# A change to a kernel

A Trainium2 kernel in Tile. Each change is traced through the code before it is run; then its result is given, and at the end why.

## The inputs

From the reference program:

~~~python
D_MODEL = 1024
BATCH = 1
SEQ = 512
DEPTH = 1
GRID_W = 64
CTX_LEN = 256
D_MIX = D_MODEL
HEAD_DIM = 64
D_NA = D_MIX // 2
D_RW = D_MIX - D_NA
H_NA = D_NA // HEAD_DIM
H_RW = D_RW // HEAD_DIM
NA_KH = 8
NA_KW = 16
NA_CB = 16
NA_CBW = 2 * NA_CB
RW_LORA_W = 64
RW_LORA_A = 64
RW_LORA_G = 128
N_DIR = 2
D_RW_IN = 3 * D_RW + N_DIR * (RW_LORA_W + RW_LORA_A) + RW_LORA_G
D_IN = 3 * D_NA + D_RW_IN
MOE_GROUPS = 4
MOE_PER_GROUP = 8
N_EXPERTS = MOE_GROUPS * MOE_PER_GROUP
MOE_TOPK = 2
D_EXPERT = 512
ROPE_THETA = 10000.0
NORM_EPS = 1e-6
RW_LN_EPS = 64e-5
NEG = -1e30
kernel_name = 'hymba_natten_rwkv7_hmoe_dit_block'
_drawn_inputs = setup_inputs
def setup_inputs(seed: int = 0) -> dict:
    key = jax.random.key(seed)
    ks = iter(jax.random.split(key, 40))
    f32 = jnp.float32
    nrm = lambda shape, s: jax.random.normal(next(ks), shape, f32) * s
    L, D = DEPTH, D_MODEL
    w0_base = jnp.tile(-6.0 + 5.0 * jnp.linspace(0.0, 1.0, HEAD_DIM, dtype=f32) ** 0.9, H_RW)
    return {
        'x': nrm((BATCH, SEQ, D), 1.0),
        'c': nrm((BATCH, D), 1.0),
        'ctx': nrm((BATCH, CTX_LEN, D), 1.0),
        'c_ctx': nrm((D,), 1.0),
        'w_mod': nrm((L, D, 6 * D), 0.5 * D ** -0.5),
        'b_mod': nrm((L, 6 * D), 0.02),
        'norm1_g': 1.0 + nrm((L, D), 0.02),
        'norm2_g': 1.0 + nrm((L, D), 0.02),
        'w_in': nrm((L, D, D_IN), D ** -0.5),
        'na_q_g': 1.0 + nrm((L, HEAD_DIM), 0.02),
        'na_k_g': 1.0 + nrm((L, HEAD_DIM), 0.02),
        'na_rpb': nrm((L, H_NA, 2 * NA_KH - 1, 2 * NA_KW - 1), 0.2),
        'rw_mu_prev': 0.5 * jax.random.uniform(next(ks), (L, D_RW_IN), f32),
        'rw_mu_next': 0.5 * jax.random.uniform(next(ks), (L, D_RW_IN), f32),
        'rw_w0': w0_base + nrm((L, N_DIR, D_RW), 0.1),
        'rw_w_up': nrm((L, N_DIR, RW_LORA_W, D_RW), 0.1),
        'rw_a0': nrm((L, N_DIR, D_RW), 0.1),
        'rw_a_up': nrm((L, N_DIR, RW_LORA_A, D_RW), RW_LORA_A ** -0.5),
        'rw_g_up': nrm((L, RW_LORA_G, D_RW), RW_LORA_G ** -0.5),
        'rw_k_k': 0.85 + nrm((L, D_RW), 0.02),
        'rw_k_a': 1.0 + nrm((L, D_RW), 0.02),
        'rw_r_k': nrm((L, H_RW, HEAD_DIM), 0.1),
        'rw_ln_g': 1.0 + nrm((L, D_RW), 0.02),
        'rw_ln_b': nrm((L, D_RW), 0.02),
        'w_out': nrm((L, D_MIX, D), D_MIX ** -0.5),
        'moe_wg': nrm((L, D, MOE_GROUPS), D ** -0.5),
        'moe_bg': nrm((L, MOE_GROUPS), 0.01),
        'moe_we': nrm((L, MOE_GROUPS, D, MOE_PER_GROUP), D ** -0.5),
        'moe_be': nrm((L, MOE_GROUPS, MOE_PER_GROUP), 0.01),
        'moe_w1': nrm((L, N_EXPERTS, D, D_EXPERT), D ** -0.5),
        'moe_w3': nrm((L, N_EXPERTS, D, D_EXPERT), D ** -0.5),
        'moe_w2': nrm((L, N_EXPERTS, D_EXPERT, D), D_EXPERT ** -0.5),
    }
def setup_inputs(seed=0):
    import zlib
    import numpy as np
    out = dict(_drawn_inputs(seed))
    spreads = {}
    factors = {'b_mod': 2.728,
     'norm1_g': 7.693,
     'norm2_g': 12.977,
     'na_q_g': 8.0,
     'na_k_g': 22.587,
     'na_rpb': 21.734,
     'rw_w_up': 4.942,
     'rw_a0': 8.0,
     'rw_k_k': 200.0,
     'rw_k_a': 200.0,
     'rw_ln_g': 200.0,
     'rw_ln_b': 200.0,
     'moe_bg': 33.839,
     'moe_be': 38.545}
    for name, (base, spread) in spreads.items():
        noise = np.random.default_rng([zlib.crc32(name.encode()), seed]).standard_normal(out[name].shape)
        drawn = base * np.exp(spread * noise) if base else spread * noise
        out[name] = __import__('jax').numpy.asarray(drawn.astype(out[name].dtype))
    for name, factor in factors.items():
        out[name] = (out[name] * factor).astype(out[name].dtype)
    return out
~~~

## The kernel

This version passes the check below. Parts that the changes do not touch are left out, as marked.

~~~python
import numpy as np
from contextlib import ExitStack
import concourse.bass as bass
import concourse.tile as tile
from concourse import mybir
from concourse._compat import with_exitstack
F32 = mybir.dt.float32
F32R = mybir.dt.float32r
I32 = mybir.dt.int32
BF16 = mybir.dt.bfloat16
AF = mybir.ActivationFunctionType
ALU = mybir.AluOpType
# ... lines 13 to 16 left out
KT = 8
SEQ = 512
CTX = 256
TOK = SEQ + CTX
# ... lines 21 to 50 left out
def rope_pack():
# ... lines 52 to 57 left out
    for ax in range(2):
        for hf in range(2):
            out[0, ax, hf] = cos[:, ax].T
# ... lines 61 to 66 stand in the diff
    cs = np.clip(np.arange(64) - 8, 0, 48)
# ... lines 68 to 74 stand in the diff
        dr = np.broadcast_to(kr[None] - qr[:, None] + 7, ok.shape)
        dc = np.clip(kc[None] - qc[:, None], -15, 15) + 15
# ... lines 77 to 87 left out
def layout(i):
# ... lines 89 to 106 left out
    rk = np.asarray(i['rw_r_k'][0])
# ... lines 108 to 130 left out
    o['w1'] = np.asarray(i['moe_w1'][0])
# ... lines 132 to 144 stand in the diff
        s.dbg = dbg or {}
        s.strict, s.filler, s.early, s.PO, s.fin = False, None, False, None, {}
# ... lines 147 to 149 left out
    def mm(s, out, l, r, start=True, stop=True):
        i = s.nc.tensor.matmul(out, l, r, start=start, stop=stop)
        return s.tc.keep_in_program_order(i) if s.strict else i
# ... lines 153 to 162 left out
    def ps(s, shape=(128, 512), tag='g', name='pg'):
        pool, bufs = s.banks[tag]
        return pool.tile(list(shape), F32, name=name, tag=tag, bufs=bufs)
    def psum_pool(s, name, **tags):
        es = ExitStack()
        pool = es.enter_context(s.tc.tile_pool(name=name, bufs=1, space=PSUM, reuse_waits="tile"))
        for t, n in tags.items():
            s.banks[t] = (pool, n)
        return es
    def act(s, out, in_, f=AF.Copy, **k):
        return s.nc.scalar.activation(out, in_, f, **k)
# ... lines 174 to 177 left out
        for _ in range(3):
# ... lines 179 to 181 left out
    def split_mm(s, out, lh, ll, rh, rl, start, stop):
        s.mm(out, lh, rh, start, False)
        s.mm(out, lh, rl, False, False)
        s.mm(out, ll, rh, False, stop)
    def run(s):
        tc, nc, ctx = s.tc, s.nc, s.ctx
        L = s.L = ctx.enter_context(tc.tile_pool(name="keep", bufs=1, side="left"))
# ... lines 189 to 200 left out
        s.VD = dt([768, 512], F32, name="VDd")
# ... lines 202 to 206 left out
        s.gs = L.tile([128, 512], F32, name="gs")
        s.modv = L.tile([128, 16], F32, name="modv")
        s.gate = dt([2, 1024], F32, name="gated")
        s.small_params()
        A = ExitStack()
        s.PA = A.enter_context(tc.tile_pool(name="pa", bufs=1, side="left", reuse_waits="tile"))
        s.hth = [s.PA.tile([128, TOK], F32R, name=f"hth{k}") for k in range(KT)]
        s.htl = [s.PA.tile([128, TOK], F32R, name=f"htl{k}") for k in range(KT)]
        psa = s.psum_pool("psa", pr=3, sv=1)
        s.norm1()
# ... lines 217 to 225 stand in the diff
        nc.vector.tensor_tensor(s.mu0, prm[:, P_MU:P_MU + 15], prm[:, P_MU + 15:P_MU + 30], ALU.add)
        nc.vector.tensor_scalar(s.mu0, s.mu0, -1.0, 1.0, op0=ALU.mult, op1=ALU.add)
        s.qg = L.tile([128, 1], F32, name="qg")
        nc.vector.tensor_scalar(s.qg, prm[:, P_QG:P_QG + 1], 0.125, None, op0=ALU.mult)
        s.a0h = L.tile([128, 12], F32, name="a0h")
# ... lines 231 to 236 left out
        s.act(t, cc, AF.Tanh, scale=0.5)
        nc.vector.tensor_scalar(t, t, 0.5, 0.5, op0=ALU.mult, op1=ALU.add)
        nc.vector.tensor_tensor(s.scc[:, :, 0:2], t.rearrange("p (k m) -> p k m", m=2), cc.rearrange("p (k m) -> p k m", m=2), ALU.mult)
    def norm1(s):
        tc, nc = s.tc, s.nc
        with tc.tile_pool(name="p0", bufs=1, side="right", reuse_waits="tile") as P0:
            xs = []
            for i in range(6):
                xt = P0.tile([128, 1024], F32, name="xt", bufs=6)
# ... lines 246 to 274 left out
        pm = s.ps(tag='rm' if j % 2 else 'sv', name="pm")
        for kt in range(KT):
# ... lines 277 to 283 left out
        pc = s.ps((128, 8), tag='nt', name="pc")
# ... lines 285 to 294 left out
        pl, pcx = s.ps(tag='pr', name="ptl"), s.ps((128, 256), tag='ip', name="ptc")
# ... lines 296 to 300 left out
        hs = P0.tile([128, TOK], F32, name="hs", bufs=2)
# ... lines 302 to 309 left out
        hs = []
# ... lines 311 to 322 left out
            pt = s.ps((128, b - a), tag='ip', name="ip")
# ... lines 324 to 336 left out
        for pt, a, b in s.in_tile(nm):
# ... lines 338 to 341 left out
    def rwkv_prep(s):
        tc, nc, L, PA = s.tc, s.nc, s.L, s.PA
        with tc.tile_pool(name="pb", bufs=1, side="right", reuse_waits="tile") as PB:
# ... lines 345 to 349 left out
            for d in range(2):
# ... lines 351 to 353 left out
                s.th.append(t)
# ... lines 355 to 358 left out
            nc.gpsimd.memset(s.ND[:, 24:32, :], 0.0)
# ... lines 360 to 367 stand in the diff
                if p < 3:
# ... lines 369 to 381 left out
    def transposed(s, src, tag, name, tag2=None):
        p0, p1 = s.ps(tag=tag, name=name + "0"), s.ps((128, 256), tag=tag2 or tag, name=name + "1")
# ... lines 384 to 386 left out
    def rw_pair(s, p):
# ... lines 388 to 393 left out
        s.act(sq, k, AF.Square, scale=kkc)
        pn = s.ps((128, 12), tag='pr', name="pnk")
# ... lines 396 to 400 left out
        rex = PB.tile([128, 6, 128], F32, name="sq", bufs=2)
        s.act(rex.rearrange("p i (h f) -> p (i h) f", f=64), sn[:, 0:12, None].to_broadcast([128, 12, 64]))
        p0, p1 = s.transposed(rex.rearrange("p a b -> p (a b)"), 'pr', "pr")
# ... lines 404 to 415 left out
        p0, p1 = s.transposed(v, 'pr', "pv")
        s.act(vt[:, 0:4].rearrange("p a b -> p (a b)"), p0)
# ... lines 418 to 424 stand in the diff
        nc.vector.tensor_copy(s.bonus[:, :, 2 * p:2 * p + 2], pb.rearrange("p (a b) -> p a b", b=2))
        s.solve(p, NO)
    def rw_dir(s, p, d, k, r, kk, NO):
# ... lines 428 to 436 left out
        for hf in range(2):
            tk, c0 = slice(384 * hf, 384 * hf + 384), 6 * hf
            pq = s.ps((128, 384), tag='pr', name="psg")
# ... lines 440 to 445 left out
            pa = s.ps((128, 384), tag='pr', name="paf")
# ... lines 447 to 449 left out
            pe = s.ps((128, 390), tag='pr', name="pce")
# ... lines 451 to 485 left out
    def solve(s, p, NO):
# ... lines 487 to 489 left out
        T = PB.tile([128, 32, 32], F32, name="Tc")
# ... lines 491 to 567 left out
    def na_square(s, g, pts):
        PA = s.PA
        gain = s.prm[:, P_KG:P_KG + 1] if g == 'k' else s.qg
        nr = PA.tile([128, TOK], F32, name="nr", bufs=2)
        sq = PA.tile([128, TOK], F32, name="nx", bufs=2)
        for pt, a, b in pts:
# ... lines 574 to 580 left out
        nr, sq = t
        pn = s.ps((128, 12), tag='nt', name="pnn")
# ... lines 583 to 589 left out
    def na_norm(s, g, p, t):
        nc = s.nc
        nr, rex = t
        if g == 'k':
            p0, p1 = s.transposed(rex, 'nt', "pnt", 'rm')
            nc.vector.tensor_tensor(nr[:, 0:512], nr[:, 0:512], p0, ALU.mult)
            nc.vector.tensor_tensor(nr[:, 512:768], nr[:, 512:768], p1, ALU.mult)
            nc.sync.dma_start(s.KTd[p], nr)
            return 0.65
# ... lines 599 to 608 stand in the diff
            s.act(nr[:, a:b], pt)
        return nr
    def na_store(s, p, nr):
        nc, PA = s.nc, s.PA
        p0, p1 = s.transposed(nr, 'nt', "pnv", 'rm')
# ... lines 614 to 618 left out
    def na_qk(s, g, p):
# ... lines 620 to 624 left out
        nr = PA.tile([128, TOK], F32, name="nr", bufs=2)
        sq = PA.tile([128, TOK], F32, name="nx", bufs=2)
        for pt, a, b in pts:
            s.act(nr[:, a:b], pt, AF.Copy, scale=gain)
            s.act(sq[:, a:b], pt, AF.Square)
        pn = s.ps((128, 12), tag='nt', name="pnn")
# ... lines 631 to 636 left out
        rex = PA.tile([128, TOK], F32, name="nx", bufs=2)
        s.act(rex[:, 0:n].rearrange("p (b f) -> p b f", f=64), st[:, 0:nb, None].to_broadcast([128, nb, 64]))
        if g == 'k':
            p0, p1 = s.transposed(rex, 'nt', "pnt")
            nc.vector.tensor_tensor(nr[:, 0:512], nr[:, 0:512], p0, ALU.mult)
            nc.vector.tensor_tensor(nr[:, 512:768], nr[:, 512:768], p1, ALU.mult)
            nc.sync.dma_start(s.KTd[p], nr)
        else:
            p0 = s.ps(tag='nt', name="pnt0")
# ... lines 646 to 653 stand in the diff
        nr = PA.tile([128, TOK], F32, name="nr", bufs=2)
        for pt, a, b in s.in_tile(f'nv{p}'):
            s.act(nr[:, a:b], pt)
        p0, p1 = s.transposed(nr, 'nt', "pnv")
        vt = PA.tile([128, 6, 128], F32, name="nx", bufs=2)
        s.act(vt[:, 0:4].rearrange("p a b -> p (a b)"), p0)
        s.act(vt[:, 4:6].rearrange("p a b -> p (a b)"), p1)
        nc.sync.dma_start(s.NV[:, 128 * p:128 * p + 128].rearrange("(i t) f -> t i f", t=128), vt)
    def rest_mods(s, q):
        nc, PA = s.nc, s.PA
        wsrc = s.A['w_mod'].rearrange("(k p) n -> p k n", p=128)
        for j in range(2):
            c0 = 2048 + 1024 * q + 512 * j
            pm = s.ps(tag='rm', name="pm")
# ... lines 668 to 677 left out
                pc = s.ps((128, 4), tag='rm', name="pc")
# ... lines 679 to 683 left out
            else:
                row = PA.tile([1, 512], F32, name="nr", bufs=2)
                nc.sync.dma_start(row, s.A['b_mod'][2 + q, 512 * j:512 * j + 512][None])
                pr = s.ps((1, 512), tag='rm', name="pgt")
                s.mm(pr, s.cst[:, C_SEL:C_SEL + 1], mr)
                nc.vector.tensor_tensor(row, row, pr, ALU.add)
                nc.sync.dma_start(s.gate[q // 3:q // 3 + 1, 512 * j:512 * j + 512], row)
# ... lines 691 to 697 stand in the diff
        s.TTz = [PC.tile([128, 2, 4, 2, 64], F32, name=f"TTz{b}") for b in range(2)]
        for b in range(2):
            for t in (s.ARz[b], s.TTz[b]):
# ... lines 701 to 713 stand in the diff
        s.fill(PRE)
        for d in range(2):
            s.couple(0, d)
            s.turn(0, d)
# ... lines 718 to 766 stand in the diff
    def chunk(s, j, d):
        return (j + 8 if j < 4 else j - 4) if d == 0 else 11 - j
    def scan_load(s, j):
        nc, PC = s.nc, s.PC
        hs = [slice(64 * h, 64 * h + 64) for h in range(2)]
# ... lines 772 to 792 left out
                pg = s.ps(tag='sp', name="pgr")
# ... lines 794 to 798 left out
            pg = s.ps(tag='sp', name="pgr")
# ... lines 800 to 806 left out
        pt = s.ps(tag='sp', name="pkb")
# ... lines 808 to 813 left out
        s.pr = s.ps(tag='ch', name="pr")
# ... lines 815 to 817 left out
    def scan_step(s, j):
        nc, PC = s.nc, s.PC
        AR, TT, UV, KB, G, BK = s.st[j]
        lat = j >= 4
        cs = [s.chunk(j, d) for d in range(2)]
        S = s.S
        hs = [slice(64 * h, 64 * h + 64) for h in range(2)]
        col = lambda d, p: slice(256 * d + 64 * p, 256 * d + 64 * p + 64)
        f4 = lambda t: t.rearrange("k (d p v) -> k d p v", d=2, v=64)
        pr = s.pr
# ... lines 828 to 834 left out
        pu = s.ps(tag='ch', name="pu")
# ... lines 836 to 843 left out
        if j < 11:
# ... lines 845 to 847 left out
            pd = s.ps(tag='ch', name="pds")
# ... lines 849 to 854 left out
            if j:
                nc.vector.tensor_tensor(Sn, f4(pd), S, ALU.add)
                nc.vector.tensor_tensor(Sn, Sn, dc[:, :, :, None].to_broadcast(sh), ALU.mult)
            else:
                nc.vector.tensor_tensor(Sn, f4(pd), dc[:, :, :, None].to_broadcast(sh), ALU.mult)
            s.S = Sn
            s.couple(j + 1, 1)
# ... lines 862 to 868 stand in the diff
                        for d in range(2):
                            o = po[oh[d], 64 * (2 * p + h):64 * (2 * p + h) + 64]
                            if q == 0:
# ... lines 872 to 899 stand in the diff
    def finish_a(s, i):
        nc, PC = s.nc, s.PC
        o = s.oacc[:, i]
        g, V = s.fin[i]
        h8 = lambda t: t.rearrange("p (h v) -> p h v", v=64)
        st = PC.tile([128, 24], F32, name="fst", bufs=2)
        bc = lambda t: t[:, :, None].to_broadcast([128, 8, 64])
        nc.vector.tensor_reduce(st[:, 0:8], h8(o), AX.X, ALU.add)
        nc.vector.tensor_scalar(st[:, 0:8], st[:, 0:8], 1.0 / 64, None, op0=ALU.mult)
        nc.vector.tensor_tensor(h8(o), h8(o), bc(st[:, 0:8]), ALU.subtract)
        sq = PC.tile([128, 512], F32, name="fsq", bufs=1)
        s.act(sq, o, AF.Square)
        nc.vector.tensor_reduce(st[:, 8:16], h8(sq), AX.X, ALU.add)
        nc.vector.tensor_scalar(st[:, 8:16], st[:, 8:16], 1.0 / 64, LN_EPS, op0=ALU.mult, op1=ALU.add)
        s.rsqrt(st[:, 0:8], st[:, 8:16], st[:, 16:24])
        nc.vector.tensor_tensor(h8(o), h8(o), bc(st[:, 0:8]), ALU.mult)
        nc.vector.tensor_tensor(o, o, g, ALU.mult)
        nc.vector.tensor_tensor(o, o, V, ALU.add)
    def finish_b(s, i):
        nc = s.nc
        o = s.oacc[:, i]
        pt = s.ps(tag='sp', name="pft")
        for p in range(4):
# ... lines 923 to 930 stand in the diff
        s.bt = [PN.tile([128, 4, 256], F32, name=f"bt{b}") for b in range(4)]
        s.qz = [PN.tile([128, 2, 512], F32, name=f"qz{b}") for b in range(2)]
        for b in range(4):
            nc.gpsimd.memset(s.bt[b][:, 3], 0.0)
        for b in range(2):
            nc.gpsimd.memset(s.qz[b][0:64, 1], 0.0)
            nc.gpsimd.memset(s.qz[b][64:128, 0], 0.0)
        s.kp = [s.att_load(0)]
        s.V = {}
        for a in (0, 2, 1, 3, 5, 4, 6):
            s.V[a] = PN.tile([128, 512], F32, name=f"V{a}")
            nc.sync.dma_start(s.V[a], s.NV[0:512].rearrange("(r c) f -> r c f", c=64)[:, 8 * a:8 * a + 16])
            if a == 2:
                for b in range(2):
                    s.V[7 + b] = PN.tile([128, 512], F32, name=f"V{7 + b}")
                    nc.sync.dma_start(s.V[7 + b], s.NV[512 + 128 * b:640 + 128 * b])
# ... lines 947 to 956 left out
    def attention(s):
        S, PT, po = {}, {}, {}
# ... lines 959 to 965 stand in the diff
            for h in range(2):
                if 0 <= u < 16:
                    s.att_turn(u, h, S, PT)
                    yield 0.45
# ... lines 970 to 975 left out
    def att_score(s, u, h, S):
        nc, PN = s.nc, s.PN
        p, cb = divmod(u, 4)
# ... lines 979 to 981 left out
        sc = s.ps(tag='ip', name="psc")
# ... lines 983 to 995 left out
        s.act(t, t, AF.Copy, scale=m[:, 3:4])
    def att_turn(s, u, h, S, PT):
        pt = s.ps(tag='nt', name="ppt")
# ... lines 999 to 1002 left out
    def att_out(s, u, PT, po):
        nc = s.nc
        p, cb = divmod(u, 4)
        b0 = (0, 8, 24, 32)[cb]
        if cb == 0:
            po[p] = s.ps(tag='rm', name="pon")
        for a in range(4):
            v = s.V[b0 // 8 + 2 * a] if a < 2 else s.V[5 + a]
            for h in range(2):
                hh = 2 * p + h
                s.mm(po[p][64 * h:64 * h + 64, 128 * cb:128 * cb + 128], v[:, 64 * hh:64 * hh + 64],
                     PT[u, h][:, 128 * a:128 * a + 128], a == 0, a == 3)
# ... lines 1015 to 1030 stand in the diff
        nc.sync.dma_start(brow, s.A['bge'])
        s.sc2 = s.L.tile([128, 8], F32, name="sc2")
        nc.vector.scalar_tensor_tensor(s.sc2, s.modv[:, 8:16], 1.0, s.prm[:, P_N2:P_N2 + 8], op0=ALU.add, op1=ALU.mult)
# ... lines 1034 to 1127 stand in the diff
            p4 = pt.rearrange("p (a b) -> p a b", b=128)
            if b:
                nc.vector.tensor_copy(o, p4)
            else:
                s.act(o, p4)
            s.act(jk, x[:, c], AF.Square, accum_out=st[:, b:b + 1])
        nc.vector.tensor_tensor(st[:, 1:2], st[:, 0:1], st[:, 1:2], ALU.add)
        nc.vector.tensor_scalar(st[:, 1:2], st[:, 1:2], 1.0 / D, EPS, op0=ALU.mult, op1=ALU.add)
        s.rsqrt(s.rs2[:, i:i + 1], st[:, 1:2], st[:, 3:4])
    def halves(s, i):
        nc = s.nc
        xn = s.PE.tile([128, 1024], F32, name="xn", bufs=2)
# ... lines 1140 to 1165 stand in the diff
                    s.moe_batch(PM, b)
        s.overflow()
    def first_max(s, PO, oh, x, mx, n, pre):
# ... lines 1169 to 1179 left out
    def route(s, PO, lg):
        nc = s.nc
        T = lambda n, *sh: PO.tile([128, *sh], F32, name=n)
# ... lines 1183 to 1185 left out
        pr = T("pr", 4, 4, 8)
        og = ohg[:, :, :, None].to_broadcast([128, 4, 4, 8])
        nc.vector.tensor_tensor(pr, e, og, ALU.mult)
        es = T("es", 4, 8)
# ... lines 1190 to 1192 left out
        nc.vector.scalar_tensor_tensor(es, oh1, NEG, es, op0=ALU.mult, op1=ALU.add)
# ... lines 1194 to 1196 left out
        A = T("A", 5, 4, 8)
# ... lines 1198 to 1210 left out
        pt = s.ps((32, 512), name="ppt")
# ... lines 1212 to 1219 left out
        ex, w1, w2 = T("ex", 4), T("w1", 4), T("w2", 4)
# ... lines 1221 to 1236 left out
        s.cmax = s.L.tile([1, 1], mybir.dt.int32, name="cmax")
        nc.vector.tensor_copy(s.cmax, cm[0:1])
        s.dump('pp', s.pp)
# ... lines 1240 to 1251 stand in the diff
        OH = PM.tile([128, 4, 4, 64], F32R, name="OH", bufs=2)
        for i in range(4):
            nc.vector.tensor_tensor(OH[:, i], s.cst[:, None, C_IOTA:C_IOTA + 64].to_broadcast([128, 4, 64]),
                                    s.pp[:, i, e0:e0 + 4, None].to_broadcast([128, 4, 64]), ALU.is_equal)
        HS = PM.tile([128, 8, 256], F32, name="HS", bufs=HSB)
        done = [0]
        def gather(n):
            for kt in range(done[0], n):
                if kt % 2 == 0:
                    done.append(s.ps(name="pga"))
                o = done[-1][:, 256 * (kt % 2):256 * (kt % 2) + 256]
                c = slice(128 * kt, 128 * kt + 128)
                for i in range(4):
                    r = OH[:, i].rearrange("p e n -> p (e n)")
                    s.mm(o, s.xh[:, i, c], r, i == 0, False)
                    s.mm(o, s.xl[:, i, c], r, False, i == 3)
                s.act(HS[:, kt], o, AF.Identity, scale=s.sc2[:, kt:kt + 1], bias=s.modv[:, kt:kt + 1])
            done[0] = max(done[0], n)
# ... lines 1270 to 1274 left out
        for hd in range(2):
            c = slice(512 * hd, 512 * hd + 512)
            for i in range(4):
                po = s.ps(name="psc2")
                for q in range(2):
                    l = ohts[q][:, 128 * i:128 * i + 128]
                    s.mm(po, l, ys[q][0][:, c], q == 0, False)
                    s.mm(po, l, ys[q][1][:, c], False, q == 1)
# ... lines 1283 to 1289 stand in the diff
        hh = []
# ... lines 1291 to 1302 stand in the diff
        pb = s.ps(name="pbt")
        s.mm(pb, sel, s.ppT)
        oht = PM.tile([128, 512], F32R, name="oht", bufs=3)
        nc.vector.tensor_scalar(oht, pb, s.cst[:, C_SLOT:C_SLOT + 1], None, op0=ALU.is_equal)
# ... lines 1307 to 1310 left out
        cs = PM.tile([128, 1], F32, name="cs", bufs=2)
# ... lines 1312 to 1315 left out
        pt = s.ps(name="pth")
        for f in range(4):
            nc.tensor.transpose(pt[:, 128 * f:128 * f + 128], hid[:, 128 * f:128 * f + 128], s.ident)
        hT = PM.tile([128, 4, 128], F32, name="hT", bufs=2)
        s.act(hT.rearrange("p a b -> p (a b)"), pt)
        yh = PM.tile([128, 1024], F32R, name="yh", bufs=2)
        yl = PM.tile([128, 1024], F32R, name="yl", bufs=2)
        for hd in range(2):
# ... lines 1324 to 1332 stand in the diff
            nc.vector.tensor_tensor(yl[:, c], yv, yh[:, c].bitcast(F32), ALU.subtract)
        return (yh, yl), oht
    def overflow(s):
        tc, nc, L = s.tc, s.nc, s.L
        why = "counts of 512 tokens"
        mx = nc.values_load(s.cmax, min_val=0, max_val=512, skip_runtime_bounds_check_because=why)
        with tc.If(mx > 64):
            with tc.tile_pool(name="pv", bufs=1, side="right") as PV:
# ... lines 1341 to 1348 left out
                with tc.For_i(0, 224, 1) as it:
                    more = nc.values_load(act[0:1, bass.ds(it, 1)], min_val=0, max_val=1, skip_runtime_bounds_check_because="a comparison")
                    with tc.If(more > 0):
# ... lines 1352 to 1358 stand in the diff
        nc.vector.tensor_copy(cur, tab[:, bass.ds(it, 1), :].rearrange("p a b -> p (a b)"))
# ... lines 1360 to 1364 left out
        for src, dst in ((s.pp, pc), (s.cw, wc)):
# ... lines 1366 to 1372 left out
        pt = s.ps((64, 512), name="pvt")
# ... lines 1374 to 1376 left out
        HS = PV.tile([128, 8, 64], F32, name="HSv")
        pg = s.ps(name="pvg")
        for kt in range(KT):
# ... lines 1380 to 1388 left out
        cs = PV.tile([64, 1], F32, name="csv")
# ... lines 1390 to 1401 left out
        ph = s.ps((128, 256), name="pvh")
        for f in range(4):
            nc.tensor.transpose(ph[:, 64 * f:64 * f + 64], hid[:, 128 * f:128 * f + 128], s.ident[0:64, 0:64])
        hT = PV.tile([128, 4, 64], F32, name="hTv")
# ... lines 1406 to 1408 left out
        for hd in range(2):
# ... lines 1410 to 1433 left out
    A = {k[3:-5]: nc.dram_tensor(k, v.shape, mybir.dt.from_np(v.dtype), kind="ExternalInput").ap() for k, v in arrays.items()}
# ... lines 1435 to 1439 left out
~~~

## The check

Each version is built for the chip and then run in the instruction-level simulator with its race detector on. The run must end, and the outputs must be finite and agree with the reference within bounds. A version can fail by a data race, a semaphore race, a deadlock, NaN or inf, wrong values, a read of memory that it has not written, or a refusal by the build. The simulator fills memory that was never written with NaN and refuses most reads of bytes that still belong to an earlier tile. Tile gives a tile its slot at its first write; tiles of one tag take their slots in the order in which the code first writes them, while other ready work may be reordered; a deadlock over slots is found when the kernel is built.

## Change 1, to the kernel above

~~~diff
--- before.py
+++ after.py
@@ -61,6 +61,13 @@
             out[1, ax, hf] = (-sin if hf == 0 else sin)[:, ax].T
     out = out.reshape(2, 64, SEQ)
     return np.ascontiguousarray(np.concatenate([out, out], 1).transpose(1, 0, 2))
+ROWS = np.array([0, 7, 1, 6, 2, 5, 3, 4])
+def by_row(t):
+    v = t[:, 0:512].rearrange("p (r c) -> p r c", c=64)
+    return v[:, 0:4], v[:, 4:8][:, ::-1]
+def by_tile(t):
+    v = t.rearrange("p (k h c) -> p h k c", h=2, c=64)
+    return v[:, 0], v[:, 1]
 def bias_layout(rpb):
     h = rpb.shape[0]
     out = np.full((h, 128, 3, 256), NEG, rpb.dtype)
@@ -68,7 +75,7 @@
     for ty, cb in enumerate((0, 1, 3)):
         b0 = int(np.clip(cs[cb * 16], 0, 32))
         q = np.arange(128)
-        qr, qc = q // 16, cb * 16 + q % 16
+        qr, qc = ROWS[q // 16], cb * 16 + q % 16
         k = np.arange(256)
         kr, kc = k // 16 % 8, b0 + k // 128 * 16 + k % 16
         ok = (kc[None] >= cs[qc][:, None]) & (kc[None] < cs[qc][:, None] + 16)
@@ -132,13 +139,12 @@
     o['w3'] = np.asarray(i['moe_w3'][0])
     o['w2'] = np.asarray(i['moe_w2'][0])
     return {k: np.ascontiguousarray(v) for k, v in o.items()}
-ORDER = (1, 2, 0, 3)
 FILL = (2.2, 2.2, 2.6)
 PRE = 20
-AHEAD = 5
+AHEAD = 4
 LATE = (4, 8, 12)
 HSB = 2
-RING = (3, 7)
+RING = (9, 11)
 class K:
     def __init__(s, ctx, tc, A, out, dbg=None):
         s.ctx, s.tc, s.nc, s.A, s.out = ctx, tc, tc.nc, A, out
@@ -217,9 +223,8 @@
         s.rwkv_prep()
         psa.close()
         s.psc = s.psum_pool("psc", ch=2, sp=2)
-        s.mix = ExitStack()
         s.scan_and_attention(A)
-        s.moe_phase(s.mix)
+        s.moe_phase()
     def small_params(s):
         nc, L, prm = s.nc, s.L, s.prm
         s.mu0 = L.tile([128, 15], F32, name="mu0")
@@ -360,8 +365,9 @@
             s.rw_pair(0)
             gd = PB.tile([128, 512], F32, name="rot", bufs=2)
             s.rw_tile('gd', gd)
-            s.act(s.gs, gd, AF.Tanh, scale=0.5)
-            nc.vector.tensor_scalar(s.gs, s.gs, 0.5, 0.5, op0=ALU.mult, op1=ALU.add)
+            s.act(gd, gd, AF.Tanh, scale=0.5)
+            for o, a in zip(by_tile(s.gs), by_row(gd)):
+                nc.vector.tensor_scalar(o, a, 0.5, 0.5, op0=ALU.mult, op1=ALU.add)
             for p in range(4):
                 if p < 3:
                     s.rw_pair(p + 1)
@@ -418,7 +424,8 @@
         s.act(vt[:, 4:6].rearrange("p a b -> p (a b)"), p1)
         nc.sync.dma_start(s.VD[:, 128 * p:128 * p + 128].rearrange("(i t) f -> t i f", t=128), vt)
         rk = PB.tile([128, 512], F32, name="rot", bufs=2)
-        nc.gpsimd.tensor_tensor(rk, r, k[:, 0:512], ALU.mult)
+        for o, a, b in zip(by_tile(rk), by_row(r), by_row(k)):
+            nc.gpsimd.tensor_tensor(o, a, b, ALU.mult)
         pb = s.ps((128, 8), tag='pr', name="pbo")
         for i in range(4):
             s.mm(pb[:, 2 * i:2 * i + 2], rk[:, 128 * i:128 * i + 128], prm[:, P_RK + 2 * p:P_RK + 2 * p + 2])
@@ -599,10 +606,14 @@
         p0 = s.ps(tag='nt', name="pnt0")
         for i in range(4):
             s.tr(p0[:, 128 * i:128 * i + 128], rex[:, 128 * i:128 * i + 128])
-        v = lambda t: t.rearrange("f (r b c) -> f r b c", b=4, c=16)
-        nc.vector.tensor_tensor(rex[:, 0:512].rearrange("f (b r c) -> f r b c", b=4, r=8), v(nr[:, 0:512]), v(p0), ALU.mult)
+        s.query_order(rex[:, 0:512], nr, p0)
         nc.sync.dma_start(s.QT[p], rex[:, 0:512])
         return 0.43
+    def query_order(s, out, a, b):
+        o = out.rearrange("f (b k h c) -> f h k b c", b=4, k=4, h=2)
+        v = lambda t: t.rearrange("f r (b c) -> f r b c", b=4)
+        for h, x, y in zip(range(2), by_row(a), by_row(b)):
+            s.nc.vector.tensor_tensor(o[:, h], v(x), v(y), ALU.mult)
     def na_values(s, pts):
         nr = s.PA.tile([128, TOK], F32, name="nr", bufs=2)
         for pt, a, b in pts:
@@ -646,8 +657,7 @@
             for i in range(4):
                 nc.tensor.transpose(p0[:, 128 * i:128 * i + 128], rex[:, 128 * i:128 * i + 128], s.ident)
             qo = PA.tile([128, TOK], F32, name="nx", bufs=2)[:, 0:512]
-            v = lambda t: t.rearrange("f (r b c) -> f r b c", b=4, c=16)
-            nc.vector.tensor_tensor(qo.rearrange("f (b r c) -> f r b c", b=4, r=8), v(nr[:, 0:512]), v(p0), ALU.mult)
+            s.query_order(qo, nr, p0)
             nc.sync.dma_start(s.QT[p], qo)
     def na_v(s, p):
         nc, PA = s.nc, s.PA
@@ -691,7 +701,13 @@
     def scan_and_attention(s, A):
         tc, nc = s.tc, s.nc
         PCs, PNs, s.POs = ExitStack(), ExitStack(), ExitStack()
+        s.PO = None
         PC = s.PC = PCs.enter_context(tc.tile_pool(name="pc", bufs=1, side="right", reuse_waits="tile"))
+        s.oacc = PC.tile([128, 4, 512], F32, name="oacc")
+        s.gup = PC.tile([128, 512], F32, name="gup")
+        nc.sync.dma_start(s.gup, s.A['gup'])
+        s.lngb = PC.tile([128, 2, 512], F32, name="lngb")
+        nc.sync.dma_start(s.lngb, s.A['lngb'][None].to_broadcast([128, 2, 512]))
         s.BK2 = [PC.tile([128, 2, 4, 128], F32, name=f"BKj{b}") for b in range(2)]
         s.KB2 = [PC.tile([128, 2, 4, 128], F32, name=f"KBj{b}") for b in range(2)]
         s.ARz = [PC.tile([128, 2, 4, 2, 128], F32, name=f"ARz{b}") for b in range(2)]
@@ -701,13 +717,7 @@
                 f = t.rearrange("p d a h t -> p (d a) h t")
                 nc.gpsimd.memset(f[0:64, :, 1], 0.0)
                 nc.gpsimd.memset(f[64:128, :, 0], 0.0)
-        s.gup = PC.tile([128, 512], F32, name="gup")
-        nc.sync.dma_start(s.gup, s.A['gup'])
-        s.lngb = PC.tile([128, 2, 512], F32, name="lngb")
-        nc.sync.dma_start(s.lngb, s.A['lngb'][None].to_broadcast([128, 2, 512]))
-        s.oacc = PC.tile([128, 4, 512], F32, name="oacc")
         s.S = None
-        s.oseen = set()
         s.st = [s.scan_load(0), s.scan_load(1)]
         s.filler = s.other_work(A, PNs)
         s.strict = True
@@ -718,49 +728,42 @@
         s.head(0)
         for j in range(12):
             s.scan_step(j)
-            if j == 8:
-                s.finish_pre(1, s.POW, 1)
-            if j == 9:
-                s.finish_a(1)
-                s.finish_pre(2, s.POW, 1)
-                s.finish_a(2)
+            if j >= 8:
+                s.finish_a(11 - j)
+                if j < 10:
+                    s.finish_pre(9 - j)
+            if 8 < j < 11:
+                s.finish_b(12 - j)
             if j == 10:
-                s.finish_b(1)
-                s.finish_b(2)
                 s.early = True
-                s.finish_pre(0, s.PO, 2)
-                s.finish_pre(3, s.PO, 2)
-        s.finish_a(0)
-        s.finish_a(3)
         s.fill(1e9)
-        s.gated(1)
-        s.gated(2)
-        acc = s.accs()
-        s.all(s.proj((0, 3), acc, range(4)))
-        s.finish_b(0)
-        s.finish_b(3)
-        PCs.close()
-        s.psc.close()
-        s.ctx.enter_context(s.psum_pool("psg", g=4))
-        s.out_end(acc)
+        s.finish_b(1)
+        s.out_end(PCs)
     def other_work(s, A, PNs):
+        nc = s.nc
         yield from s.na_prep(3)
         A.close()
-        s.MIX = s.mix.enter_context(s.tc.tile_pool(name="mix", bufs=1, side="left", reuse_waits="tile"))
-        s.mixh = s.MIX.tile([128, 8, 512], F32R, name="mixh")
-        s.mixl = s.MIX.tile([128, 8, 512], F32R, name="mixl")
-        s.POW = s.POs.enter_context(s.tc.tile_pool(name="pw", bufs=1, side="left", reuse_waits="tile"))
-        PN = PNs.enter_context(s.tc.tile_pool(name="pn", bufs=1, side="left", reuse_waits="tile"))
-        s.att_setup(PN)
+        pool = lambda es, n: es.enter_context(s.tc.tile_pool(name=n, bufs=1, side="left", reuse_waits="tile"))
+        s.X1 = pool(s.ctx, "x1")
+        s.x1 = s.X1.tile([128, 4, 1024], F32, name="x1")
+        s.MIX = pool(s.POs, "mix")
+        s.mixa = [s.MIX.tile([128, 4, 512], F32R, name=n) for n in ("mA", "mB")]
+        s.POW = pool(s.POs, "pw")
+        s.g1 = s.POW.tile([128, 1024], F32, name="g1")
+        nc.sync.dma_start(s.g1, s.gate[0:1].to_broadcast([128, 1024]))
+        s.att_setup(pool(PNs, "pn"))
         yield 10.0
         yield from s.attention()
         PNs.close()
-        s.out_setup()
-        s.acc = s.accs()
-        yield from s.proj((1, 2), s.acc, range(4))
+        s.out_setup(pool(s.POs, "po"))
+        s.finish_pre(3)
+        s.finish_pre(2)
+        yield 0.9
+        yield from s.proj_na()
         while not s.early:
             yield 100.0
-        yield from s.proj((1, 2), s.acc, range(4, 8))
+        s.accs = [[s.ps(tag=t, name="acc") for t in tt] for tt in (('ip', 'ip'), ('nt', 'rm'))]
+        yield from s.proj_rw((3, 2), s.accs)
     def all(s, gen):
         for _ in gen:
             pass
@@ -862,7 +865,8 @@
             s.fill(f[2])
         if lat:
             po = s.ps(tag='sp', name="po")
-            oh = [slice(64 * (c % 2), 64 * (c % 2) + 64) for c in cs]
+            k, side = (cs[0], 0) if cs[0] < 4 else (cs[1], 1)
+            oh = [slice(64 * (d ^ side), 64 * (d ^ side) + 64) for d in range(2)]
             for q in range(2):
                 for p in range(4):
                     for h in range(2):
@@ -872,28 +876,26 @@
                                 s.mm(o, AR[:, d, p, h, 64:128], S[:, d, p], p == 0 and h == 0, False)
                             else:
                                 s.mm(o, G[:, d, p, h, 64:128], UV[:, d, 2 * p + h], False, p == 3 and h == 1)
-            for d in range(2):
-                c = cs[d]
-                dst = s.oacc[oh[d], c // 2]
-                if c in s.oseen:
-                    nc.vector.tensor_tensor(dst, po[oh[d], :], dst, ALU.add)
-                else:
-                    s.act(dst, po[oh[d], :])
-                s.oseen.add(c)
+            dst = s.oacc[:, k]
+            if j < 8:
+                s.act(dst, po)
+            else:
+                nc.vector.tensor_tensor(dst, po, dst, ALU.add)
         s.st.append(s.scan_load(j + 2) if j < 10 else None)
         if j < 11:
             s.turn(j + 1, 1)
             s.head(j + 1)
-    def finish_pre(s, i, P, bufs):
-        nc = s.nc
+    def finish_pre(s, i):
+        nc, P = s.nc, s.PO
         h8 = lambda t: t.rearrange("p (h v) -> p h v", v=64)
-        V = P.tile([128, 512], F32, name="fV", bufs=bufs)
-        nc.sync.dma_start(V, s.VD[128 * i:128 * i + 128])
+        V = P.tile([128, 512], F32, name="fV", bufs=2)
+        for h, c in enumerate((i, 7 - i)):
+            nc.sync.dma_start(V[64 * h:64 * h + 64], s.VD[64 * c:64 * c + 64])
         nc.gpsimd.tensor_tensor(h8(V), h8(V), s.bonus[:, i, :, None].to_broadcast([128, 8, 64]), ALU.mult)
         nc.gpsimd.tensor_tensor(V, V, s.lngb[:, 1], ALU.add)
         pg = s.ps(tag='sp', name="pgg")
         s.mm(pg, s.gs[:, 128 * i:128 * i + 128], s.gup)
-        g = P.tile([128, 512], F32, name="fg", bufs=bufs)
+        g = P.tile([128, 512], F32, name="fg", bufs=2)
         nc.vector.tensor_tensor(g, s.lngb[:, 0], pg, ALU.mult)
         nc.vector.tensor_tensor(V, V, pg, ALU.mult)
         s.fin[i] = g, V
@@ -923,8 +925,9 @@
             s.tr(pt[:, 128 * p:128 * p + 128], o[:, 128 * p:128 * p + 128])
         tk = slice(128 * i, 128 * i + 128)
         p4 = pt.rearrange("p (a b) -> p a b", b=128)
-        s.act(s.mixh[:, 4:8, tk], p4)
-        nc.vector.tensor_tensor(s.mixl[:, 4:8, tk], p4, s.mixh[:, 4:8, tk].bitcast(F32), ALU.subtract)
+        h, l = s.mixb
+        s.act(h[:, :, tk], p4)
+        nc.vector.tensor_tensor(l[:, :, tk], p4, h[:, :, tk].bitcast(F32), ALU.subtract)
     def att_setup(s, PN):
         nc = s.nc
         s.PN = PN
@@ -959,7 +962,7 @@
         for u in range(-1, 17):
             p, cb = divmod(u, 4)
             if u == 14:
-                s.wpre = {(0, h): s.wout(0, h) for h in range(2)}
+                s.wpre = [s.wout(k, 0, s.POW, 2) for k in range(2)]
             if 0 < u < 17:
                 s.att_out(u - 1, PT, po)
                 yield 0.95
@@ -1015,16 +1018,17 @@
         if cb == 3:
             nat = lambda t: t.rearrange("f (r b c) -> f b r c", b=4, c=16)
             src = po[p].rearrange("f (b r c) -> f b r c", b=4, c=16)
-            s.act(nat(s.mixh[:, p]), src)
-            nc.vector.tensor_tensor(nat(s.mixl[:, p]), src, nat(s.mixh[:, p].bitcast(F32)), ALU.subtract)
+            h, l = s.mixa
+            s.act(nat(h[:, p]), src)
+            nc.vector.tensor_tensor(nat(l[:, p]), src, nat(h[:, p].bitcast(F32)), ALU.subtract)
     COLS = [slice(512 * hd, 512 * hd + 512) for hd in range(2)]
-    def accs(s):
-        return [[s.ps(tag=t, name="acc") for t in tt] for tt in (('ip', 'ip'), ('nt', 'rm'))]
-    def out_setup(s):
-        nc = s.nc
-        PO = s.PO = s.POs.enter_context(s.tc.tile_pool(name="po", bufs=1, side="left", reuse_waits="tile"))
-        s.g1 = PO.tile([128, 1024], F32, name="g1")
-        nc.sync.dma_start(s.g1, s.gate[0:1].to_broadcast([128, 1024]))
+    def out_setup(s, PO):
+        nc = s.nc
+        s.PO = PO
+        s.mixb = [PO.tile([128, 4, 512], F32R, name=n) for n in ("mixh", "mixl")]
+        for i in (3, 2, 1, 0):
+            for h, c in enumerate((i, 7 - i)):
+                nc.sync.dma_start(s.x1[64 * h:64 * h + 64, i], s.A['x'][64 * c:64 * c + 64])
         wge = PO.tile([128, KT, 36], F32, name="wge")
         nc.sync.dma_start(wge, s.A['wge'])
         brow = PO.tile([1, 36], F32, name="brow")
@@ -1034,94 +1038,99 @@
         s.wgs = PO.tile([128, KT, 36], F32, name="wgs")
         nc.vector.tensor_tensor(s.wgs, wge, s.sc2[:, :, None].to_broadcast([128, KT, 36]), ALU.mult)
         s.wge, s.brow = wge, brow
+        s.rs2 = s.L.tile([128, 4], F32, name="rs2")
         s.browb = PO.tile([128, 36], F32, name="browb")
         s.lg = PO.tile([128, 4, 36], F32, name="lg")
     def router_bias(s):
-        pr = s.ps((1, 36), name="pbr")
+        pr = s.ps((1, 36), tag='sp', name="pbr")
         for kt in range(KT):
             s.mm(pr, s.modv[:, kt:kt + 1], s.wge[:, kt], kt == 0, kt == KT - 1)
         s.nc.vector.tensor_tensor(s.brow, s.brow, pr, ALU.add)
-        pb = s.ps((128, 36), name="pbb")
+        pb = s.ps((128, 36), tag='sp', name="pbb")
         s.mm(pb, s.cst[0:1, C_ONE:C_ONE + 128], s.brow)
         s.act(s.browb, pb)
-    def wout(s, kt, hd):
-        nc = s.nc
-        P = s.POW if s.PO is None or (2 * kt + hd) % 2 else s.PO
-        w = P.tile([128, 512], F32, name="wo", bufs=3)
+    def wout(s, kt, hd, P, bufs):
+        nc = s.nc
+        w = s.POW.tile([128, 512], F32, name="wo", bufs=2)
         nc.sync.dma_start(w, s.A['w_out'][128 * kt:128 * kt + 128, s.COLS[hd]])
-        wh = P.tile([128, 512], F32R, name="woh", bufs=3)
-        wl = P.tile([128, 512], F32R, name="wol", bufs=3)
+        nc.gpsimd.tensor_tensor(w, w, s.g1[:, s.COLS[hd]], ALU.mult)
+        wh = P.tile([128, 512], F32R, name="woh", bufs=bufs)
+        wl = P.tile([128, 512], F32R, name="wol", bufs=bufs)
         s.act(wh, w)
-        (nc.gpsimd if hd else nc.vector).tensor_tensor(wl, w, wh.bitcast(F32), ALU.subtract)
+        nc.vector.tensor_tensor(wl, w, wh.bitcast(F32), ALU.subtract)
         return wh, wl
-    def proj(s, two, acc, kts):
-        todo = [(kt, hd) for kt in kts for hd in range(2)]
-        ws = [s.wpre.pop(x) if x in s.wpre else s.wout(*x) for x in todo[:AHEAD]]
+    def proj_na(s):
+        todo = [(kt, hd) for hd in range(2) for kt in range(4)]
+        rest = [(kt, hd) for kt in range(4, 8) for hd in range(2)]
+        ws, s.wrw = s.wpre, []
+        h, l = s.mixa
         for n, (kt, hd) in enumerate(todo):
-            if n + AHEAD < len(todo):
-                ws.append(s.wout(*todo[n + AHEAD]))
-            if kts[-1] == 7 and n >= 4:
-                if n < 7:
-                    continue
-                now = [(todo[m], ws[m], z) for z in range(2) for m in range(4, 8)]
-            else:
-                now = [(todo[n], ws[n], z) for z in range(2)]
-            for (kt, hd), (wh, wl), z in now:
-                t = slice(128 * two[z], 128 * two[z] + 128)
-                s.split_mm(acc[z][hd], s.mixh[:, kt, t], s.mixl[:, kt, t], wh, wl, kt == 0, kt == KT - 1)
+            while len(ws) < min(n + 2, 8):
+                ws.append(s.wout(*todo[len(ws)], s.POW, 2))
+            if kt == 0:
+                acc = [s.ps(tag=t, name="acc") for t in ('ip', 'ip', 'nt', 'rm')]
+            for i in (3, 2, 1, 0):
+                t = slice(128 * i, 128 * i + 128)
+                s.split_mm(acc[i], h[:, kt, t], l[:, kt, t], *ws[n], kt == 0, kt == 3)
+                if kt == 3:
+                    s.residual(i, hd, acc[i])
                 yield 0.65
-    def gated(s, i):
-        s.ot = getattr(s, 'ot', {})
-        acc = s.acc[(1, 2).index(i)] if i in (1, 2) else s.acc[(0, 3).index(i)]
-        for hd in range(2):
-            t = s.ot[i, hd] = s.PO.tile([128, 512], F32, name="ot", bufs=4)
-            s.nc.vector.tensor_tensor(t, acc[hd], s.g1[:, s.COLS[hd]], ALU.mult)
-    def out_end(s, acc):
+        s.wrw = [s.wout(kt, hd, s.PO, 8) for kt, hd in rest]
+    def residual(s, i, hd, acc):
+        x = s.x1[:, i, s.COLS[hd]]
+        s.nc.vector.tensor_tensor(x, acc, x, ALU.add)
+    def proj_rw(s, tiles, accs):
+        h, l = s.mixb
+        for n in range(8):
+            kt, hd = n // 2, n % 2
+            for i, acc in zip(tiles, accs):
+                t = slice(128 * i, 128 * i + 128)
+                s.split_mm(acc[hd], h[:, kt, t], l[:, kt, t], *s.wrw[n], kt == 0, kt == 3)
+                if kt == 3:
+                    s.residual(i, hd, acc[hd])
+                yield 0.65
+    def out_end(s, PCs):
         nc, tc, ctx = s.nc, s.tc, s.ctx
+        xt = s.MIX.tile([128, 8, 256], F32, name="xnt0", tag="mA")
+        s.router_bias()
+        s.norm2(3, xt, 0, 'ch')
+        acc = [[s.ps(tag=t, name="acc") for t in tt] for tt in (('ip', 'ip'), ('nt', 'rm'))]
+        for n, _ in enumerate(s.proj_rw((1,), acc[0:1])):
+            if n == 3:
+                s.norm2(2, xt, 1, 'ch')
+        lt = s.logits(xt, 'ch')
+        s.logits_end((3, 2), lt, 'ch')
+        s.finish_b(0)
+        PCs.close()
+        s.psc.close()
+        ctx.enter_context(s.psum_pool("psg", g=4))
+        s.PE = s.POs.enter_context(tc.tile_pool(name="pe", bufs=1, side="left", reuse_waits="tile"))
+        xt = s.MIX.tile([128, 8, 256], F32, name="xnt1", tag="mB")
+        for n, _ in enumerate(s.proj_rw((0,), acc[1:2])):
+            if n == 3:
+                s.norm2(1, xt, 0)
+        s.norm2(0, xt, 1)
+        s.logits_end((1, 0), s.logits(xt))
+        s.strict = False
         PX = s.PX = ctx.enter_context(tc.tile_pool(name="px", bufs=1, side="right", reuse_waits="tile"))
-        s.x1 = PX.tile([128, 4, 1024], F32, name="x1")
-        for i in ORDER:
-            nc.sync.dma_start(s.x1[:, i], s.A['x'][128 * i:128 * i + 128])
+        s.xl = PX.tile([128, 4, 1024], F32R, name="xl")
         s.xh = PX.tile([128, 4, 1024], F32R, name="xh")
-        s.xl = PX.tile([128, 4, 1024], F32R, name="xl")
         s.mod5b = PX.tile([128, 1024], F32, name="mod5b")
         s.pp = PX.tile([128, 4, 32], F32, name="pp")
         s.cw = PX.tile([128, 4, 32], F32, name="cw")
-        s.rs2 = s.L.tile([128, 4], F32, name="rs2")
-        s.router_bias()
-        s.PE = s.POs.enter_context(tc.tile_pool(name="pe", bufs=1, side="left", reuse_waits="tile"))
-        xt = s.PE.tile([128, 8, 256], F32, name="xnt")
-        g = s.proj((0, 3), acc, range(4, 8))
-        for n, _ in enumerate(g):
-            if n == LATE[0]:
-                s.norm2(1, xt, 0)
-            if n == LATE[1]:
-                s.norm2(2, xt, 1)
-            if n == LATE[2]:
-                lt = s.logits(xt)
-        s.acc = acc
         nc.sync.dma_start(s.mod5b, s.gate[1:2].to_broadcast([128, 1024]))
-        xt = s.PE.tile([128, 8, 256], F32, name="xnt")
-        s.gated(0)
-        s.norm2(0, xt, 0)
-        s.gated(3)
-        s.norm2(3, xt, 1)
-        s.logits_end((1, 2), lt)
-        s.logits_end((0, 3), s.logits(xt))
-        s.strict = False
-        for i in range(4):
+        for i in (3, 2, 1, 0):
             s.halves(i)
         s.dump('lg', s.lg)
         s.dump('x1', s.x1)
-    def norm2(s, i, xt, z):
-        nc, PO = s.nc, s.PE
+    def norm2(s, i, xt, z, tag='g'):
+        nc, PO = s.nc, s.PO
         st = PO.tile([128, 4], F32, name="st2", bufs=2)
         jk = PO.tile([128, 512], BF16, name="jk2", bufs=2)
         x = s.x1[:, i]
         for b in range(2):
             c = s.COLS[b]
-            (nc.vector if b or i in (0, 3) else nc.gpsimd).tensor_tensor(x[:, c], x[:, c], s.ot[i, b], ALU.add)
-            pt = s.ps(name="pt2")
+            pt = s.ps(tag=tag, name="pt2")
             for k in range(4):
                 s.tr(pt[:, 128 * k:128 * k + 128], x[:, 512 * b + 128 * k:512 * b + 128 * k + 128])
             o = xt[:, 4 * b:4 * b + 4, 128 * z:128 * z + 128]
@@ -1140,26 +1149,25 @@
         nc.vector.tensor_scalar(xn, s.x1[:, i], s.rs2[:, i:i + 1], None, op0=ALU.mult)
         s.act(s.xh[:, i], xn)
         nc.gpsimd.tensor_tensor(s.xl[:, i], xn, s.xh[:, i].bitcast(F32), ALU.subtract)
-    def logits(s, xt):
-        pl = s.ps((36, 256), name="plg")
+    def logits(s, xt, tag='g'):
+        pl = s.ps((36, 256), tag=tag, name="plg")
         for kt in range(KT):
             s.mm(pl, s.wgs[:, kt], xt[:, kt], kt == 0, kt == KT - 1)
-        lt = s.PE.tile([36, 256], F32, name="lt", bufs=2)
+        lt = s.PO.tile([36, 256], F32, name="lt", bufs=2)
         s.act(lt, pl)
         return lt
-    def logits_end(s, two, lt):
-        pt = s.ps((128, 2, 36), name="plt")
+    def logits_end(s, two, lt, tag='g'):
+        pt = s.ps((128, 2, 36), tag=tag, name="plt")
         for z, i in enumerate(two):
             s.tr(pt[:, z], lt[:, 128 * z:128 * z + 128], s.ident[0:36, 0:36])
             s.nc.vector.scalar_tensor_tensor(s.lg[:, i], pt[:, z], s.rs2[:, i:i + 1], s.browb, op0=ALU.mult, op1=ALU.add)
-    def moe_phase(s, mix):
+    def moe_phase(s):
         tc, nc = s.tc, s.nc
         with ExitStack() as es:
             s.rings = [es.enter_context(tc.tile_pool(name="wt0", bufs=1, side="right", reuse_waits="tile"))]
             s.nload = 0
             s.route(s.PE, s.lg)
             s.POs.close()
-            mix.close()
             s.rings.append(es.enter_context(tc.tile_pool(name="wt1", bufs=1, side="left", reuse_waits="tile")))
             with tc.tile_pool(name="pm", bufs=1, side="left", reuse_waits="tile") as PM:
                 for b in range(8):
@@ -1240,12 +1248,19 @@
         s.dump('cw', s.cw)
     def wload(s, e, m, b):
         nc = s.nc
-        r = 0 if s.nload % sum(RING) < RING[0] else 1
-        s.nload += 1
-        t = s.rings[r].tile([128, 4, 512], F32, name=f"wt{r}", bufs=RING[r])
-        src = s.A['w2'][e, :, 512 * b:512 * b + 512] if m == 'w2' else s.A[m][e, 512 * b:512 * b + 512]
-        nc.sync.dma_start(t, src.rearrange("(k p) f -> p k f", p=128))
-        return t
+        ts = []
+        for q in range(2):
+            r = 0 if s.nload % sum(RING) < RING[0] else 1
+            s.nload += 1
+            if m == 'w2':
+                t = s.rings[r].tile([128, 4, 256], F32, name=f"wt{r}", bufs=RING[r])
+                src = s.A['w2'][e, :, 512 * b + 256 * q:512 * b + 256 * q + 256]
+            else:
+                t = s.rings[r].tile([128, 2, 512], F32, name=f"wt{r}", bufs=RING[r])
+                src = s.A[m][e, 512 * b + 256 * q:512 * b + 256 * q + 256]
+            nc.sync.dma_start(t, src.rearrange("(k p) f -> p k f", p=128))
+            ts.append(t)
+        return ts
     def moe_batch(s, PM, b):
         nc = s.nc
         e0 = 4 * b
@@ -1283,7 +1298,10 @@
                 x = s.x1[:, i, c]
                 nc.vector.tensor_tensor(x, po, x, ALU.add)
                 if b == 7:
-                    nc.sync.dma_start(s.out[128 * i:128 * i + 128, c], x)
+                    s.store(i, c)
+    def store(s, i, c):
+        for h, r in enumerate((i, 7 - i)):
+            s.nc.sync.dma_start(s.out[64 * r:64 * r + 64, c], s.x1[64 * h:64 * h + 64, i, c])
     def moe_pair(s, PM, e, OH, HS, gather):
         nc = s.nc
         hs = [slice(64 * h, 64 * h + 64) for h in range(2)]
@@ -1291,12 +1309,12 @@
         for m in ('w1', 'w3'):
             ph = s.ps(tag='ip', name="ph")
             for b in range(2):
-                gather(4 * b + 4)
                 ws = [s.wload(e + h, m, b) for h in range(2)]
                 for k in range(4):
                     kt = 4 * b + k
+                    gather(kt // 2 * 2 + 2)
                     for h in range(2):
-                        s.mm(ph[hs[h], :], HS[:, kt, hs[h]], ws[h][:, k], kt == 0, kt == KT - 1)
+                        s.mm(ph[hs[h], :], HS[:, kt, hs[h]], ws[h][k // 2][:, k % 2], kt == 0, kt == KT - 1)
             hh.append(ph)
         sel = PM.tile([32, 128], F32R, name="sel", bufs=2)
         nc.vector.tensor_copy(sel.rearrange("p (a b) -> p a b", b=64), s.ident[0:32, e:e + 2, None].to_broadcast([32, 2, 64]))
@@ -1324,9 +1342,10 @@
             py = s.ps(tag=('rm' if hd else 'nt'), name="py")
             c = slice(512 * hd, 512 * hd + 512)
             ws = [s.wload(e + h, 'w2', hd) for h in range(2)]
-            for f in range(4):
-                for h in range(2):
-                    s.mm(py[hs[h], :], hT[:, f, hs[h]], ws[h][:, f], f == 0, f == 3)
+            for q in range(2):
+                for f in range(4):
+                    for h in range(2):
+                        s.mm(py[hs[h], 256 * q:256 * q + 256], hT[:, f, hs[h]], ws[h][q][:, f], f == 0, f == 3)
             yv = PM.tile([128, 512], F32, name="yv", bufs=2)
             nc.vector.scalar_tensor_tensor(yv, py, cs, s.mod5b[:, c], op0=ALU.mult, op1=ALU.mult)
             s.act(yh[:, c], yv)
@@ -1352,7 +1371,7 @@
                         e = nc.values_load(ei[0:1, bass.ds(it, 1)], min_val=0, max_val=31, skip_runtime_bounds_check_because="a table")
                         s.overflow_body(PV, it, e, tab)
                 for i in range(4):
-                    nc.sync.dma_start(s.out[128 * i:128 * i + 128], s.x1[:, i])
+                    s.store(i, slice(0, 1024))
     def overflow_body(s, PV, it, e, tab):
         nc = s.nc
         cur = PV.tile([128, 2], F32, name="cur")
~~~

### Trace

1. Hunks in order.
- ROWS, `by_row`, `by_tile`, `bias_layout`: query order.
- Constants: RING (9, 11).
- `run`/`moe_phase`: `s.mix` goes.
- `gs`, `rk`, `query_order`: columns written in the new order.
- pc pool: `oacc`, `gup`, `lngb` allocated earlier.
- Step loop: `finish_a`/`finish_pre`/`finish_b` moved.
- `other_work`: x1, mix (mA, mB), pw, pn, po on the left.
- `scan_step`: one write of `oacc[:, k]`.
- `finish_pre`, `finish_b`: fV/fg in po, `mixb`.
- `wout`, `proj_na`, `proj_rw`, `out_end`, `norm2`, logits: gate folded into w_out, accumulators on ip, ip, nt, rm.
- `wload`, `moe_pair`, `store`: half-size weight tiles, output in row order.

2. Is the permutation consistent? Tile k holds row k in half 0 and row 7-k in half 1. `by_row` gives rows 0..3 and 7,6,5,4; `by_tile` gives halves h=0,1 over k. Position 2k+h is thus row 0,7,1,6,2,5,3,4, which is ROWS. `query_order` writes "(b k h c)", so `q // 16` = 2k+h inside a block and `qr = ROWS[q // 16]` agrees. `nat` puts po at r·64+16b+c with r = 2k+h, so token tile i is columns 128i on. x1 loads chunks i and 7-i, VD likewise, and `store` writes rows 64r with r = i, 7-i. All agree.

3. Are the new operands legal? `query_order` has three free dims (k, b, c), as the replaced call had, and one PSUM input, `p0`; the Trainium skill (PSUM) allows at most one PSUM tensor input to a VectorE instruction. The reversed dim is a free dim with step -64 inside the row: row 7 begins at column 448 and the last read row is 4, so it stays within 512 columns. GpSimd's `rk` product is SBUF only. Whether the slicing syntax accepts `::-1` is builder behaviour, and nothing printed decides it.

4. `scan_step` halves. j=4: cs=[0,7], k=0, side 0, so d=0 takes partitions 0-63 and d=1 takes 64-127. j=7: cs=[3,4], k=3. j=8: cs=[4,3], k=3, side 1, so d=0 (row 4) takes 64-127. j=11: cs=[7,0], k=0. Trips 4-7 copy tiles 0-3 once and trips 8-11 add to 3,2,1,0. Both halves of po are written before the full-height read. `finish_a(11 - j)` follows exactly the second contribution.

5. Does `s.fin[3]` exist at `finish_a(3)` after j=8? It is set in the filler, after attention. Budget by then: PRE 20 plus nine trips of 2.2+2.2+2.6 = 7.0, so 83, if each trip spends all three. Known cost: 10.0 + 16·0.95 + 32·0.45 = 39.6, plus scores and `na_prep(3)`, whose yields are left out. Scores at 0.9 for 32 units would make about 68, with `na_prep(3)` still to be added. The fill code is left out, so this closes only as likely; a miss would be a Python error during the build.

6. fV/fg have two slots. The writes go 3, 2, 1 (after `finish_a(3)`), 0 (after `finish_a(2)`). Each reuse follows the previous owner's last reader in program order. `finish_b(3)` and `finish_b(2)` come at j=9 and j=10, before `s.early`; tiles 3 and 2 of `mixb` are therefore written before `proj_rw((3, 2))`. Tile 1 is written before `out_end` and tile 0 before `proj_rw((0,))`. No unwritten read.

7. wout rings. `wpre` is (0,0),(1,0), matching `todo[0:2]`. n=0 loads nothing; n=1 loads the third into slot 0 after the matmuls of n=0; n=6 loads the eighth. With two slots the reuse always trails the matmuls. `wrw` needs eight pairs, bufs 8, with index n = 2(kt-4)+hd, matching `kt, hd = n // 2, n % 2`. g1 multiplies columns of w_out, so the gate is exact. The gate rows come from `rest_mods`, which uses PA and so precedes `A.close()`.

8. PSUM in the projections. `proj_na` first-writes in order rm, nt, ip, ip; for hd=1 the four slots wait on `residual` reads emitted at kt=3 of hd=0. Each acc is a bank of its own, so start flags do not cross. `accs` is taken only after those residuals. In `out_end`, acc[0] uses ip, ip and acc[1] uses nt, rm; tags ch and sp are used only before `s.psc.close()`, and 'g' after. No cycle appears.

9. xnt0 shares tag mA with `mixa[0]`: 8·256·4 = 8192 bytes and 4·512·4 = 8192. The last reads of mA are the `proj_na` matmuls, long before. xnt1 on mB likewise. z order: (3,2) and (1,0) match `logits_end`. browb is written by `router_bias` before either.

10. Space at route, per partition, allowing 32-byte padding.
- Before: mix 32768, pw 22528, po 42112, pe 20544 + R, px 56320, wt0 24576; sum 198848 + R.
- After: x1 16384, mix 16384, pw 16384, po 64704, pe 8192 + R, px 39936, wt0 36864; sum 198848 + R. Equal.
- MoE before: 56320+24576+57344 = 138240. After: 16384+39936+36864+45056 = 138240. Equal.
- With pc open: pw side falls from 55296 to 49152 beside pn. Later mix+x1+pw+po is 113856, against the old 55296 + pn. Printed pn tiles are 43008 bytes, and the rest of pn is left out. The break-even is 58560 in pn; K, score and probability tiles plausibly exceed it.

11. Pool nesting on the left: x1, mix, pw, pn, then pn closed, po, pe. `POs.close()` removes pe, po, pw, mix, leaving x1 below wt1. On the right PCs closes before px opens. LIFO holds.

12. Weight halves. w1/w3: row block 512b+256q, tile k//2, index k%2, so row 128·kt is right. w2: columns 512b+256q, output columns 256q of py. Would q=1's start at f=0 damage q=0? The Trainium skill (PSUM) says first_mm clears bits over the bank and quadrants, not data. q=0 has finished with f=3, so its data stands. h=0 and h=1 use separate quadrants.

13. `gather(kt // 2 * 2 + 2)`: kt=0 fills 0,1; kt=2 fills 2,3; kt=6 fills 6,7. Each even kt appends a fresh bank and both halves are issued before the call returns, so HS[:, kt] has its writer before the read. For w3 it does nothing.

14. Weighing. Riskiest new access: the permuted query tiles against the bias and output, closed by `qr = ROWS[q // 16]` and `store`. What stays open is whether the filler reaches `finish_pre(3)` by j=8, the pn-versus-po room, and acceptance of the reversed slice. All three would be build refusals, and none is shown by a printed line. The exactly balanced byte totals point to a version that fits. The forecast is a pass.

Verdict before the run: it passes the check (chance of passing: 77 in 100).

### Result

The version passed the check.

## Why change 1 passed

A near version read memory that it had not written, or went out of bounds:

~~~text
RuntimeError: Attempt to read data for sbuf tensor mixh_6585 (id: 816) accessed memory that's potentially conflicting with
  - bt0_4814 (line 934, id: 663)
~~~

From that version to this one:

~~~diff
--- before.py
+++ after.py
@@ -738,4 +738,5 @@
                 s.early = True
         s.fill(1e9)
+        s.finish_b(1)
         s.out_end(PCs)
     def other_work(s, A, PNs):
@@ -762,5 +763,4 @@
         while not s.early:
             yield 100.0
-        s.finish_b(2)
         s.accs = [[s.ps(tag=t, name="acc") for t in tt] for tt in (('ip', 'ip'), ('nt', 'rm'))]
         yield from s.proj_rw((3, 2), s.accs)
~~~

The place that could most easily have broken is tile 1 of `s.mixb`. The two tiles of `s.mixb`, `mixh` and `mixl`, live in the po pool, opened only after `PNs.close()`, so their bytes may earlier have held pn tiles such as `bt0`. Only `finish_b(i)` writes columns 128·i to 128·i+127.

The step loop calls `s.finish_b(12 - j)` for j=9 and 10, covering tiles 3 and 2, and `out_end` calls `s.finish_b(0)`. Tile 1 has one writer, `s.finish_b(1)`, after `s.fill(1e9)` and before `s.out_end(PCs)`. `finish_a(1)` ran at j=10, so `s.oacc[:, 1]` is finished by then. Inside `out_end`, `s.proj_rw((1,), acc[0:1])` reads the columns as `h[:, kt, t]`.

The near version lacked that call. Its message says that a read of `mixh` meets bytes of `bt0`. It does not name the reading instruction: likely the tile-1 matmul of `proj_rw`, since columns 128 to 255 then had no writer. The rule, most reads of bytes still belonging to an earlier tile are refused, is the check's, and the message shows it applied.

On a chip. No chip run of this version is shown, and a pass in the simulator leaves that open.

The trace in hindsight. Step 6 decided it: it lists a writer for each tile of `mixb` and closes tile 1 with "Tile 1 is written before `out_end`", the write that the near version lacked. Step 14 instead ranked the permuted query tiles as riskiest.

The byte sums of step 10 recount: 198848 + R and 138240 on both sides, 43008 printed in pn, 58560 to break even. Step 5 guessed score yields of 0.9 and rested on the left-out fill code; step 10 guessed the rest of pn; step 3 left the reversed slice to the builder. The pass settles these three for this build: the filler reached `finish_pre(3)` in time, the space sufficed, and the slice was accepted.

To carry over. When a change spreads the per-tile writes of one buffer over a loop, a filler generator and a tail, list for each tile index the call that writes it and the first call that reads it. A missing index leaves bytes that were never written, or that still belong to an earlier tile, to be read.
